# A change to a kernel

A Trainium2 kernel in Tile for eight cores. Each change is traced through the code before it is run; then its result is given, and at the end why.

## The inputs

From the reference program:

~~~python
D_MODEL = 1024
BATCH = 1
SEQ = 512
DEPTH = 2
N_A = DEPTH // 2
N_B = DEPTH - N_A
HG_HEADS = 8
HG_EXPAND = 128
HG_FDIM = HG_HEADS * HG_EXPAND
HG_HEAD_V = D_MODEL // HG_HEADS
HG_CHUNK = 64
DA_HEADS = 8
DA_HEAD_DIM = D_MODEL // (2 * DA_HEADS)
DA_V_DIM = 2 * DA_HEAD_DIM
DA_QDIM = DA_HEADS * 2 * DA_HEAD_DIM
DA_VDIM_TOTAL = DA_HEADS * DA_V_DIM
Q_BLOCK = 128
REL_BUCKETS = 32
REL_MAX_DIST = 128
D_FF = 2816
CONV_W = 3
EPS = 1e-6
kernel_name = 'yoco_hgrn2_diffattn_convffn'
_drawn_inputs = setup_float32
def setup_float32(seed: int = 0) -> dict:
    key = jax.random.key(0)
    ks = jax.random.split(key, 22)
    def nrm(k, shape, scale):
        return jax.random.normal(k, shape, jnp.float32) * scale
    def gain(k, shape):
        return 1.0 + nrm(k, shape, 0.02)
    D = D_MODEL
    return {
        'x': nrm(ks[0], (BATCH, SEQ, D), 1.0),
        'a_w_in': nrm(ks[1], (N_A, D, 3 * HG_FDIM + HG_HEADS * HG_HEAD_V), D ** -0.5),
        'a_w_out': nrm(ks[2], (N_A, HG_HEADS * HG_HEAD_V, D), (HG_HEADS * HG_HEAD_V) ** -0.5),
        'a_gnorm': gain(ks[3], (N_A, HG_HEADS * HG_HEAD_V)),
        'a_lb_logits': nrm(ks[4], (N_A + 1, HG_FDIM), 0.5),
        'b_w_q': nrm(ks[5], (N_B, D, DA_QDIM), D ** -0.5),
        'b_w_o': nrm(ks[6], (N_B, DA_VDIM_TOTAL, D), DA_VDIM_TOTAL ** -0.5),
        'b_lam_q1': nrm(ks[7], (N_B, DA_HEAD_DIM), 0.1),
        'b_lam_k1': nrm(ks[8], (N_B, DA_HEAD_DIM), 0.1),
        'b_lam_q2': nrm(ks[9], (N_B, DA_HEAD_DIM), 0.1),
        'b_lam_k2': nrm(ks[10], (N_B, DA_HEAD_DIM), 0.1),
        'b_subln': gain(ks[11], (N_B, DA_V_DIM)),
        'kv_norm': gain(ks[12], (D,)),
        'kv_w': nrm(ks[13], (D, DA_QDIM + DA_VDIM_TOTAL), D ** -0.5),
        'rel_table': nrm(ks[14], (REL_BUCKETS, DA_HEADS), 0.5),
        'norm_mix': gain(ks[15], (DEPTH, D)),
        'norm_ffn': gain(ks[16], (DEPTH, D)),
        'ffn_w_up': nrm(ks[17], (DEPTH, D, 2 * D_FF), D ** -0.5),
        'ffn_conv_w': nrm(ks[18], (DEPTH, CONV_W, 2 * D_FF), CONV_W ** -0.5),
        'ffn_conv_b': nrm(ks[19], (DEPTH, 2 * D_FF), 0.02),
        'ffn_w_down': nrm(ks[20], (DEPTH, D_FF, D), D_FF ** -0.5),
        'final_norm': gain(ks[21], (D,)),
    }
def setup_float32(seed=0):
    import zlib
    import numpy as np
    out = dict(_drawn_inputs(seed))
    spreads = {}
    factors = {'a_gnorm': 4.178,
     'b_lam_k1': 24.272,
     'b_lam_q2': 21.912,
     'b_lam_k2': 33.955,
     'b_subln': 24.53,
     'kv_norm': 4.083,
     'norm_ffn': 2.907,
     'final_norm': 7.537,
     'b_lam_q1': 8.0,
     'ffn_conv_b': 2.777}
    for name, (base, spread) in spreads.items():
        noise = np.random.default_rng([zlib.crc32(name.encode()), seed]).standard_normal(out[name].shape)
        drawn = base * np.exp(spread * noise) if base else spread * noise
        out[name] = __import__('jax').numpy.asarray(drawn.astype(out[name].dtype))
    for name, factor in factors.items():
        out[name] = (out[name] * factor).astype(out[name].dtype)
    return out
def setup_inputs():
    return {k: jnp.asarray(v).astype(jnp.bfloat16) for k, v in setup_float32(0).items()}
~~~

## The kernel

This version passes the check below. Parts that the changes do not touch are left out, as marked.

~~~python
import math
import numpy as np
import ml_dtypes
from concourse import mybir
import concourse.bass as bass
BF = mybir.dt.bfloat16
F32 = mybir.dt.float32
HF = mybir.dt.float16
U8 = mybir.dt.uint8
ALU = mybir.AluOpType
AF = mybir.ActivationFunctionType
AX = mybir.AxisListType
EPS = 1e-6
GROUPS = [list(range(8))]
LAMBDA_INIT = 0.8 - 0.6 * math.exp(-0.3 * 1)
NEG = -1e30
MS = (128, 128, 96)
R8 = ("core_a", "core_b", "hbm")
def input_shard_spec():
    return {
        "a_gnorm": (None, R8),
        "a_lb_logits": (None, R8),
        "norm_ffn": (None, R8),
        "a_w_out": (None, None, R8),
        "b_w_q": (None, None, R8),
        "b_w_o": (None, None, R8),
        "ffn_w_down": (None, R8, None),
        "rel_table": (None, R8),
    }
def _bucket(n):
    n = max(n, 0)
    if n < 16:
        return n
    v = np.log(np.float32(max(n, 1)) / np.float32(16)) / np.float32(math.log(128 / 16))
    return min(16 + int(np.float32(v) * np.float32(16)), 31)
def _consts():
    eye = np.eye(128, dtype=np.float32)
    anti = eye[::-1].copy()
    s = np.arange(128)
    mask = ((s[:, None] <= s[None, :]) & (s[:, None] // 64 == s[None, :] // 64)).astype(np.uint8)
    onehot = np.zeros((33, 640), np.float32)
    for m in range(640):
        rel = 511 - m
        onehot[_bucket(rel) if rel >= 0 else 32, m] = 1.0
    fold = np.zeros((128, 68), np.float32)
    for p in range(128):
        fold[p, 3 + 4 * (p % 16)] = 1.0
    place = np.zeros((128, 1920), np.float32)
    place[:, 896:1024] = eye
    m4 = (s[:64, None] // 4 == s[None, :64] // 4).astype(np.float32)
    b = lambda a: a.astype(ml_dtypes.bfloat16)
    return dict(eye=b(eye), anti=b(anti), mask=mask, onehot=b(onehot), fold=b(fold), place=b(place), m4=m4)
def kernel(tc, ins, outs):
    nc = tc.nc
    V, A, P, T, SP = nc.vector, nc.scalar, nc.gpsimd, nc.tensor, nc.sync
    C = {k: nc.inline_tensor(v, name="kc_" + k) for k, v in _consts().items()}
    rk = nc.sync.partition_id()
    rkp = nc.gpsimd.partition_id()
    ds = bass.ds
    out_flat = outs[0][0].flatten()
    with (
        tc.sbuf_pool(name="w", bufs=1) as wp,
        tc.sbuf_pool(name="a", bufs=1) as ap_,
        tc.sbuf_pool(name="t", bufs=2) as tp,
        tc.tile_pool(name="dr", bufs=1, space=bass.MemoryType.DRAM) as dr,
        tc.tile_pool(name="psm", bufs=4, space=bass.MemoryType.PSUM) as psm,
        tc.tile_pool(name="pss", bufs=4, space=bass.MemoryType.PSUM) as pss,
    ):
        def mm():
            return psm.tile([128, 512], F32, name="mm", tag="mm")
        def sm():
            return pss.tile([128, 512], F32, name="sm", tag="sm")
        def smb():
            return pss.tile([128, 1024], BF, name="smb", tag="sm")
        xsb = wp.tile([128, 4, 1024], BF, name="xsb", tag="e0")
        xv = ins["x"][0].rearrange("(n p) d -> p n d", p=128)
        ident = wp.tile([128, 128], BF, name="ident")
        stg = wp.tile([24, 128], BF, name="stg")
        stb = wp.tile([6, 128], BF, name="stb")
        stc = wp.tile([16, 352], BF, name="stc")
        win = wp.tile([128, 4, 8, 128], BF, name="win", tag="e2")
        wiv = ins["a_w_in"][0].rearrange("(k p) (s f) -> p s k f", p=128, s=4)
        anti = wp.tile([128, 128], BF, name="anti")
        onehot = wp.tile([33, 640], BF, name="onehot")
        tab = wp.tile([33, 1], BF, name="tab")
        V.memset(tab[:], NEG)
        mask = wp.tile([128, 128], U8, name="mask")
        ones = wp.tile([128, 128], BF, name="ones")
        onesf = wp.tile([128, 256], F32, name="onesf")
        negh = wp.tile([128, 4], F32, name="negh")
        xc = wp.tile([128, 4, 128], BF, name="xc")
        cw = ins["ffn_conv_w"][:, :, :].rearrange("l t (g c) -> (l t g) c", g=2)
        cb = ins["ffn_conv_b"][:, :].rearrange("l (g c) -> (l g) c", g=2)
        lamv = wp.tile([128, 4, 64], BF, name="lamv")
        kvw = ins["kv_w"][:, :].rearrange("d (s c) -> s d c", s=2)
        def wtile(name, tag=None):
            return wp.tile([128, 8, 128], BF, name=name, tag=tag or name)
        def colw(t, src):
            SP.dma_start(out=t[:], in_=src.rearrange("(k p) c -> p k c", p=128))
        wout, wk, wq, wv, wo = wtile("wout", "e3"), wtile("wk"), wtile("wq"), wtile("wv"), wtile("wo")
        wup = [wp.tile([128, 2, 8, 352], BF, name=f"wup{l}") for l in range(2)]
        wdn = [wp.tile([128, 3, 1024], BF, name="wdn0"), None]
        def load_up(l):
            uv = ins["ffn_w_up"][l].rearrange("(k p) (g c) -> p g k c", p=128, g=2)
            for g in range(2):
                SP.dma_start(out=wup[l][:, g], in_=uv[:, g, :, ds(rk * 352, 352)])
        def load_dn(l):
            for j, m in enumerate(MS):
                SP.dma_start(out=wdn[l][0:m, j], in_=ins["ffn_w_down"][l][j * 128 : j * 128 + m, :])
        def load_in(s_):
            SP.dma_start(out=win[:, s_], in_=wiv[:, s_, :, ds(rk * 128, 128)])
        A.dma_start(out=stg[0:16, :], in_=ins["norm_mix"][:, :].rearrange("l (k p) -> (l k) p", p=128))
        A.dma_start(out=stg[16:24, :], in_=ins["kv_norm"][:].rearrange("(k p) -> k p", p=128))
        A.dma_start(out=stb[1:3, :], in_=ins["a_lb_logits"][:, :])
        A.dma_start(out=stb[0:1, :], in_=ins["a_gnorm"][:, :])
        P.dma_start(out=stc[0:12, :], in_=cw[:, ds(rkp * 352, 352)])
        P.dma_start(out=stc[12:16, :], in_=cb[:, ds(rkp * 352, 352)])
        P.dma_start(out=stb[3:4, :], in_=ins["b_subln"][:, :])
        P.dma_start(out=stb[4:6, :], in_=ins["norm_ffn"][:, :])
        identh = wp.tile([128, 128], HF, name="identh")
        epsc = wp.tile([128, 1], F32, name="epsc")
        P.memset(epsc[:], EPS)
        econ = wp.tile([128, 2], F32, name="econ")
        P.memset(econ[:], math.e)
        P.memset(negh[:], -0.5)
        P.memset(ones[:], 1.0)
        P.memset(onesf[:], 1.0)
        SP.dma_start(out=ident[:], in_=C["eye"][:, :])
        with tc.manual_schedule(engines={mybir.EngineType.SP}):
            for n in range(2):
                SP.dma_start(out=xsb[:, n, :], in_=xv[:, n, :])
            load_in(1)
            for n in range(2, 4):
                SP.dma_start(out=xsb[:, n, :], in_=xv[:, n, :])
            load_in(0)
            load_in(2)
            SP.dma_start(out=mask[:], in_=C["mask"][:, :])
            load_in(3)
            SP.dma_start(out=xc[:], in_=xv[:, :, ds(rk * 128, 128)])
            colw(wout, ins["a_w_out"][0])
            load_up(0)
            load_dn(0)
            SP.dma_start(out=onehot[:], in_=C["onehot"][:, :])
            SP.dma_start(out=tab[0:32, :], in_=ins["rel_table"][:, :])
            SP.dma_start(out=anti[:], in_=C["anti"][:, :])
            for i, nm in enumerate(("b_lam_q1", "b_lam_k1", "b_lam_q2", "b_lam_k2")):
                SP.dma_start(out=lamv[:, i, :], in_=ins[nm][0:1, :].to_broadcast([128, 64]))
            colw(wk, kvw[0][:, ds(rk * 128, 128)])
            colw(wq, ins["b_w_q"][0])
            colw(wv, kvw[1][:, ds(rk * 128, 128)])
        fold = wp.tile([128, 68], BF, name="fold")
        m4 = wp.tile([64, 64], F32, name="m4")
        fgain = wp.tile([64, 256], BF, name="fgain")
        fg_src = ins["final_norm"][:].rearrange("(g c) -> g c", g=4)
        fg4 = wp.tile([4, 256], BF, name="fg4")
        sel4 = wp.tile([4, 64], BF, name="sel4")
        csel = nc.inline_tensor(
            (np.arange(4)[:, None] == (np.arange(64)[None, :] % 4)).astype(ml_dtypes.bfloat16), name="kc_sel4"
        )
        H2 = range(2)
        big = [[ap_.tile([128, 8, 256], HF, name=f"rx_{i}{h}") for h in H2] for i in range(5)]
        r_o, r_x1, r_y0, r_x2, r_o2 = big
        r_x3, r_f = r_x1, [r_y0[0], r_x2[0], r_y0[1], r_x2[1]]
        r_y1 = [t[:].rearrange("p (n g) c -> p n (g c)", n=2) for t in r_o]
        s_o, s_x1, s_x2, s_x3 = [[ap_.tile([128, 8, 2], F32, name=f"sx_{i}{h}") for h in H2] for i in range(4)]
        shared = [t for lst in (*big, s_o, s_x1, s_x2, s_x3) for t in lst]
        with tc.collective(replica_groups=GROUPS, shared_outs=[t[:] for t in shared], sems=28) as cc:
            free_sems = list(cc.sems)
            def xchg(dst, src, **pat):
                s = free_sems.pop(0)
                inc = cc.remote_dma_broadcast_einops(dst, src, remote_sem=s, **pat)
                cc.wait_inc(s, inc, acquire=[dst])
            def gather(dst, src):
                xchg(dst[:], src, repeat="R p f -> S p R f")
            def power(ss, n, dt=F32):
                r = tp.tile([128, n], dt, name=f"rs_r{n}", tag=f"rs_r{n}{dt}", bufs=4)
                P.tensor_tensor(r[:], ss, negh[:, 0:n], op=ALU.pow)
                return r
            def mean(ss, dim, n):
                t = tp.tile([128, n], F32, name=f"rs_t{n}", tag=f"rs_t{n}", bufs=3)
                V.tensor_scalar(t[:], ss, 1.0 / dim, EPS, op0=ALU.mult, op1=ALU.add)
                return t
            def bcast(r, n, name):
                ps = sm()
                for i in range(n):
                    T.matmul(ps[:, i * 128 : (i + 1) * 128], lhsT=r[:, i : i + 1].to_broadcast([128, 128]), rhs=ident[:], start=True, stop=True)
                rb = tp.tile([128, n * 128], F32, name=name, tag="rb", bufs=3)
                A.copy(rb[:], ps[:, 0 : n * 128])
                return rb
            def norm_a(recv, both=False):
                t = tp.tile([128, 2], F32, name="tot", tag="tot", bufs=3)
                V.reduce_sum(t[:], recv[:].rearrange("p r n -> p n r"), axis=AX.X)
                r = power(t[:], 2, HF)
                return r, t
            def send_ssq(dst, sq):
                ps = sm()
                for i in range(2):
                    T.matmul(ps[:, i : i + 1], lhsT=sq[:, i * 128 : (i + 1) * 128], rhs=ones[:, 0:1], start=True, stop=True)
                t = tp.tile([128, 2], F32, name="ssend", tag="ssend", bufs=4)
                V.tensor_scalar(t[:], ps[:, 0:2], 1.0 / 1024.0, EPS / 8.0, op0=ALU.mult, op1=ALU.add)
                gather(dst, t[:])
            vec = wp.tile([128, 128], F32, name="vec")
            col = lambda i: vec[:, i : i + 1]
            g0 = vec[:, 0:8]
            gn, subln = col(24), col(27)
            gf = [col(28), col(29)]
            vc = wp.tile([128, 3, 16], F32, name="vc")
            V.memset(vc[:], 0.0)
            convw = lambda l, j, t, g: vc[:, j, l * 6 + t * 2 + g : l * 6 + t * 2 + g + 1]
            convb = lambda l, j, g: vc[:, j, 12 + l * 2 + g : 13 + l * 2 + g]
            hT = wp.tile([128, 8, 512], HF, name="hT", tag="e1")
            ss0 = [tp.tile([128, 2], F32, name=f"ss0{h}", bufs=1) for h in H2]
            rst0, rb0 = [], []
            ld = tp.tile([128, 1], F32, name="ld", bufs=1)
            lt = tp.tile([128, 1], F32, name="lt", bufs=1)
            la = wp.tile([128, 2], F32, name="la")
            lan = wp.tile([128, 1], F32, name="lan")
            scm = []
            for n in range(4):
                s_ = ap_.tile([128, 128], BF, name=f"scm{n}")
                P.memset(s_[:], 0.0)
                scm.append(s_)
            uu = {}
            for j in range(3):
                u = ap_.tile([128, 2, 514], HF, name=f"u{j}")
                P.memset(u[:, :, 0:2], 0.0)
                uu[0, j] = uu[1, j] = u
            qz = [[ap_.tile([128, 256], HF, name=f"qz{h}{c}") for c in range(2)] for h in H2]
            for h in H2:
                for c in range(2):
                    P.memset(qz[h][c][64 * (1 - c) : 64 * (1 - c) + 64, :], 0.0)
            diag = {}
            def make_diag(l, j, g):
                d = diag[l, j, g] = wp.tile([128, 3, 128], BF, name=f"diag{l}{j}{g}")
                for t in range(3):
                    P.tensor_scalar(d[:, t, :], ident[:], convw(l, j, t, g), None, op0=ALU.mult)
            def proj(seg, h):
                ps = mm()
                for k in range(8):
                    T.matmul(ps[:, 0:256], lhsT=win[:, seg, k, :], rhs=hT[:, k, h * 256 : (h + 1) * 256], start=(k == 0), stop=(k == 7))
                return ps
            pts = {}
            def x_t(n):
                pts[n] = smb()
                ptv = pts[n][:].rearrange("p (k t) -> p k t", k=8)
                for k in range(8):
                    T.transpose(ptv[:, k, :], xsb[:, n, k * 128 : (k + 1) * 128], ident[:])
            def x_e(n):
                ptv = pts[n][:].rearrange("p (k t) -> p k t", k=8)
                o_ = hT[:, :, n * 128 : (n + 1) * 128]
                V.tensor_tensor(o_[:, 0:5], ptv[:, 0:5], g0[:, 0:5].unsqueeze(2).to_broadcast([128, 5, 128]), op=ALU.mult)
                for k in range(5, 8):
                    A.activation(o_[:, k], ptv[:, k], AF.Copy, scale=g0[:, k : k + 1])
            def x_s(n):
                sc = ss0[n // 2][:, n % 2 : n % 2 + 1]
                jk = tp.tile([128, 1024], BF, name="junk", tag="junk")
                if n % 2:
                    V.scalar_tensor_tensor(jk[:], xsb[:, n], 1.0, xsb[:, n], op0=ALU.mult, op1=ALU.mult, accum_out=sc)
                else:
                    A.activation(jk[:], xsb[:, n], AF.Square, accum_out=sc)
            r0h = []
            def x_norm(h):
                t = mean(ss0[h][:], 1024.0, 2)
                r16 = power(t[:], 2, HF)
                rst0.append(power(t[:], 2))
                r0h.append(r16)
            th, kk, qs, eq, ek, vv, zq, zg, sgl = [], [], [], [], [], [], [], [], []
            bcum = ap_.tile([128, 512], F32, name="bcum")
            bv_ = bcum[:].rearrange("p (c t) -> p c t", t=64)
            gd = tp.tile([128, 8], F32, name="gd", bufs=1)
            G = wp.tile([128, 8], F32, name="G")
            dmid = []
            def gate_f(h):
                ps = proj(1, h)
                rb0.append(bcast(r0h[h], 2, f"rb0{h}"))
                z = tp.tile([128, 256], F32, name="zf", tag="z", bufs=4)
                V.tensor_tensor(z[:], ps[:, 0:256], rb0[h][:], op=ALU.mult)
                t = ap_.tile([128, 256], F32, name=f"th{h}")
                A.activation(t[:], z[:], AF.Tanh, scale=0.5)
                th.append(t)
            def gate_k(h):
                k_ = ap_.tile([128, 256], HF, name=f"kk{h}")
                V.tensor_scalar(k_[:], th[h][:], lan[:], la[:, 0:1], op0=ALU.mult, op1=ALU.add)
                kk.append(k_)
            zps = {}
            def in_zm(seg, h):
                zps[seg, h] = proj(seg, h)
            def in_ze(seg, h, lst):
                ps = zps[seg, h]
                z = ap_.tile([128, 256], F32, name=f"z{seg}{h}", tag=f"z{seg}{h}")
                V.tensor_tensor(z[:], ps[:, 0:256], rb0[h][:], op=ALU.mult)
                lst.append(z)
            def in_v(h):
                ps = mm()
                for n in range(2):
                    for k in range(8):
                        t0 = h * 256 + n * 128
                        T.matmul(ps[:, n * 128 : (n + 1) * 128], lhsT=hT[:, k, t0 : t0 + 128], rhs=win[:, 2, k, :], start=(k == 0), stop=(k == 7))
                vps_[h] = ps
            vps_ = {}
            def out_v(h):
                ps = vps_[h]
                for n in range(2):
                    v_ = ap_.tile([128, 128], HF, name=f"vv{h}{n}")
                    A.activation(v_[:], ps[:, n * 128 : (n + 1) * 128], AF.Copy, scale=rst0[h][:, n : n + 1])
                    vv.append(v_)
            lfs = []
            def decay_ln(h):
                lf = tp.tile([128, 256], F32, name="lf", tag="lf")
                A.activation(lf[:], th[h][:], AF.Ln, scale=la[:, 0:1], bias=la[:, 1:2])
                lfs.append(lf)
            def decay_scan(h):
                V.tensor_tensor_scan(
                    bcum[:, h * 256 : (h + 1) * 256], onesf[:], lfs[h][:],
                    0.0 if h == 0 else bcum[:, 255:256], op0=ALU.mult, op1=ALU.add,
                )
            def decay_mid(h):
                d = tp.tile([128, 256], F32, name="dd", tag="dd")
                cs = slice(4 * h, 4 * h + 4)
                V.tensor_tensor(d[:].rearrange("p (c t) -> p c t", t=64), bv_[:, cs, :], bv_[:, cs, 31:32].to_broadcast([128, 4, 64]), op=ALU.subtract)
                V.tensor_scalar(d[:], d[:], 85.0, -85.0, op0=ALU.min, op1=ALU.max)
                dmid.append(d)
                a0, a1 = (0, 3) if h == 0 else (3, 7)
                V.tensor_tensor(gd[:, a0:a1], bv_[:, a0 + 1 : a1 + 1, 31], bv_[:, a0:a1, 31], op=ALU.subtract)
            def decay_exp(h):
                d = dmid[h]
                a0, a1 = (0, 3) if h == 0 else (3, 7)
                e2 = ap_.tile([128, 256], BF, name=f"ek{h}")
                A.activation(e2[:], d[:], AF.Exp, scale=-1.0)
                A.activation(G[:, a0:a1], gd[:, a0:a1], AF.Exp)
                e1 = ap_.tile([128, 256], BF, name=f"eq{h}")
                A.activation(e1[:], d[:], AF.Exp)
                eq.append(e1)
                ek.append(e2)
            def silu_q(h):
                q_ = ap_.tile([128, 256], HF, name=f"qs{h}")
                A.activation(q_[:], zq[h][:], AF.Silu)
                qs.append(q_)
            def silu_g(h):
                sg = ap_.tile([128, 256], HF, name=f"sgl{h}")
                A.activation(sg[:], zg[h][:], AF.Silu)
                sgl.append(sg)
            x0 = wp.tile([128, 512], F32, name="x0")
            xg0 = wp.tile([128, 512], F32, name="xg0")
            def own_x():
                pt = smb()
                for n in range(4):
                    T.transpose(pt[:, n * 128 : (n + 1) * 128], xc[:, n, :], ident[:])
                A.copy(x0[:], pt[:, 0:512])
                A.activation(xg0[:], pt[:, 0:512], AF.Copy, scale=gf[0])
            state = [None, None]
            qe, ke, hops, sbs, kts = {}, {}, {}, {}, {}
            def recur_k(h):
                ke[h] = tp.tile([128, 256], BF, name="ke", tag="ke")
                V.tensor_tensor(ke[h][:], kk[h][:], ek[h][:], op=ALU.mult)
            def recur_t(h):
                for n in range(2):
                    pk = smb()
                    T.transpose(pk[:, 0:128], ke[h][:, n * 128 : (n + 1) * 128], ident[:])
                    kt = kts[2 * h + n] = tp.tile([128, 128], BF, name="kt", tag="kt")
                    V.tensor_copy(kt[:], pk[:, 0:128])
            def recur_s(gnn):
                recur_c(2 * gnn)
                recur_c(2 * gnn + 1)
            def recur_c(gc):
# ... lines 366 to 370 left out
                    U = tp.tile([128, 128], F32, name="U", tag="U", bufs=7)
# ... lines 372 to 376 left out
                    Sb = sbs[gc] = tp.tile([128, 128], BF, name="Sb", tag="Sb", bufs=7)
                    A.activation(Sb[:], U[:], AF.Copy, scale=G[:, gc : gc + 1])
            def recur_q(h):
                qe[h] = tp.tile([128, 256], BF, name="qe", tag="qe")
                V.tensor_tensor(qe[h][:], qs[h][:], eq[h][:], op=ALU.mult)
                hops[h] = mm()
                ps = scp[h] = sm()
                for n in range(2):
                    sl = slice(n * 128, (n + 1) * 128)
                    T.matmul(ps[:, sl], lhsT=ke[h][:, sl], rhs=qe[h][:, sl], start=True, stop=True)
            scp = {}
            def recur_m(h):
                for n in range(2):
                    V.copy_predicated(scm[2 * h + n][:], mask[:], scp[h][:, n * 128 : (n + 1) * 128])
            def recur_o(h):
                ops = hops[h]
                for n in range(2):
                    gnn = 2 * h + n
                    sl = slice(n * 128, (n + 1) * 128)
                    T.matmul(ops[:, sl], lhsT=vv[gnn][:], rhs=scm[gnn][:], start=True, stop=False)
                    for c in range(2):
                        gc = 2 * gnn + c
                        if gc > 0:
                            cs = slice(n * 128 + c * 64, n * 128 + c * 64 + 64)
                            T.matmul(ops[:, cs], lhsT=sbs[gc - 1][:], rhs=qe[h][:, cs], start=False, stop=(c == 1))
            def recur_out(h):
                og = ap_.tile([128, 256], HF, name=f"og{h}", tag=f"og{h}")
                V.scalar_tensor_tensor(og[:], hops[h][:, 0:256], gn, sgl[h][:], op0=ALU.mult, op1=ALU.mult)
                gather(r_o[h], og[:])
                sq = tp.tile([128, 256], BF, name="sq", tag="sq")
                A.activation(sq[:], hops[h][:, 0:256], AF.Square)
                return lambda: send_ssq(s_o[h], sq)
            vecb = wp.tile([128, 24], F32, name="vecb")
            def foldw(w, c0):
                for k in range(0, 8, 2):
                    P.tensor_tensor(w[:, k : k + 2, :].bitcast(HF), w[:, k : k + 2, :], vecb[:, c0 + k : c0 + k + 2].unsqueeze(2).to_broadcast([128, 2, 128]), op=ALU.mult)
            x1 = [ap_.tile([128, 256], F32, name=f"x1{h}") for h in H2]
            rbo, xs1 = {}, {}
            def mix_norm(h):
                rbo[h] = norm_a(s_o[h])[0]
            def mix(h, mid=None):
                ps = mm()
                for k in range(8):
                    T.matmul(ps[:, 0:256], lhsT=wout[:, k, :], rhs=r_o[h][:, k, :], start=(k == 0), stop=(k == 7))
                if mid:
                    mid()
                rb = bcast(rbo[h], 2, f"rbo{h}")
                t1 = tp.tile([128, 256], F32, name="t1", tag="t1")
                V.tensor_tensor(t1[:], ps[:, 0:256], rb[:], op=ALU.mult)
                xs = xs1[h] = ap_.tile([128, 256], HF, name=f"xs1{h}")
                V.scalar_tensor_tensor(xs[:], t1[:], gf[0], xg0[:, h * 256 : (h + 1) * 256], op0=ALU.mult, op1=ALU.add)
                gather(r_x1[h], xs[:])
                return t1
            def mix_x(h, t1):
                V.tensor_tensor(x1[h][:], t1[:], x0[:, h * 256 : (h + 1) * 256], op=ALU.add)
                sq = tp.tile([128, 256], BF, name="sq", tag="sq")
                A.activation(sq[:], x1[h][:], AF.Square)
                return lambda: send_ssq(s_x1[h], sq)
            rbf, hhs = {}, {}
            def ffn_norm(l, h, rs):
                rbf[l, h] = norm_a(rs)[0]
            ups = {}
            def up(l, h, j, g, ev=True):
                m = MS[j]
                rx = (r_x1, r_x3)[l][h]
                if g == 0:
                    ups[j] = mm()
                psv = ups[j][:].rearrange("p (g t) -> p g t", g=2)
                if g == 1 and j == 0:
                    rbf[l, h] = bcast(rbf[l, h], 2, f"rbf{l}{h}")
                for k in range(8):
                    T.matmul(psv[0:m, g, :], lhsT=wup[l][:, g, k, j * 128 : j * 128 + m], rhs=rx[:, k, :], start=(k == 0), stop=(k == 7))
                if g == 1 and ev:
                    up_e(l, h, j)
            def up_e(l, h, j):
                    m = MS[j]
                    psv = ups[j][:].rearrange("p (g t) -> p g t", g=2)
                    u, rb = uu[l, j], rbf[l, h]
                    V.tensor_tensor(u[0:m, :, 2 + h * 256 : 258 + h * 256], psv[0:m], rb[0:m].unsqueeze(1).to_broadcast([m, 2, 256]), op=ALU.mult)
            def conv(l, h, j, pe=False):
                m, u = MS[j], uu[l, j]
                t0 = h * 256
                hj = ap_.tile([128, 256], HF, name=f"hh{l}{h}{j}", tag=f"hh{h}{j}")
                hhs[l, h, j] = hj
                sg = tp.tile([128, 256], HF, name="sgf", tag="sgf", bufs=3)
                cp = sm()
                cpv = cp[:].rearrange("p (g t) -> p g t", g=2)
                for g in range(2 if pe else 1):
                    for t in range(3):
                        T.matmul(cpv[0:m, g, :], lhsT=diag[l, j, g][0:m, t, 0:m], rhs=u[0:m, g, t0 + t : t0 + t + 256], start=(t == 0), stop=(t == 2))
                if pe:
                    A.activation(sg[0:m], cpv[0:m, 0, :], AF.Silu, bias=convb(l, j, 0)[0:m])
                    V.scalar_tensor_tensor(hj[0:m], cpv[0:m, 1, :], convb(l, j, 1)[0:m], sg[0:m], op0=ALU.add, op1=ALU.mult)
                    return
                c = tp.tile([128, 256], F32, name="cv", tag="cv", bufs=3)
                cl = tp.tile([128, 256], HF, name="cl", tag="cl", bufs=3)
                A.activation(c[0:m], u[0:m, 1, t0 : t0 + 256], AF.Identity, scale=convw(l, j, 0, 1)[0:m], bias=convb(l, j, 1)[0:m])
                for t in (1, 2):
                    o_ = cl if t == 2 else c
                    V.scalar_tensor_tensor(o_[0:m], u[0:m, 1, t0 + t : t0 + t + 256], convw(l, j, t, 1)[0:m], c[0:m], op0=ALU.mult, op1=ALU.add)
                A.activation(sg[0:m], cpv[0:m, 0, :], AF.Silu, bias=convb(l, j, 0)[0:m])
                V.tensor_tensor(hj[0:m], cl[0:m], sg[0:m], op=ALU.mult)
            x2 = [ap_.tile([128, 256], F32, name=f"x2{h}") for h in H2]
            ysa = wp.tile([128, 2, 8, 256], HF, name="ysa", tag="e0")
            pd0 = {}
            def down0_a(h, mid=None):
                pd0[h] = [mm() for _ in range(4)]
                for s2 in range(4):
                    if mid and s2 == 2:
                        mid()
                    psv = pd0[h][s2][:].rearrange("p (g t) -> p g t", g=2)
                    for si in range(2):
                        for j in (0, 1):
                            c0 = (2 * s2 + si) * 128
                            T.matmul(psv[:, si, :], lhsT=wdn[0][0 : MS[j], j, c0 : c0 + 128], rhs=hhs[0, h, j][0 : MS[j]], start=(j == 0 and si == 0), stop=False)
# ... lines 492 to 504 left out
            bt = wp.tile([128, 512], BF, name="bt")
            brow = wp.tile([1, 640], BF, name="brow")
            nlam = wp.tile([128, 1], F32, name="nlam")
            sgain = wp.tile([128, 1], F32, name="sgain")
            def attn_params():
                for c0, w_ in ((0, 512), (512, 128)):
                    ps = sm()
                    T.matmul(ps[0:1, 0:w_], lhsT=tab[:], rhs=onehot[:, c0 : c0 + w_], start=True, stop=True)
                    V.tensor_copy(brow[:, c0 : c0 + w_], ps[0:1, 0:w_])
                bdr = dr.tile([1, 640], BF, name="bdr")
                SP.dma_start(out=bdr[:], in_=brow[:])
                base = bdr[:]
                SP.dma_start(out=bt[:], in_=bass.AP(tensor=base.tensor, offset=base.offset, ap=[[1, 128], [1, 512]]))
            ls = tp.tile([128, 2], F32, name="ls", bufs=1)
            le = tp.tile([128, 2], F32, name="le", bufs=1)
            def attn_lam_a():
                lp = tp.tile([128, 2, 64], F32, name="lp", bufs=1)
                lv4 = lamv[:].rearrange("p (a b) c -> p a b c", b=2)
                V.tensor_tensor(lp[:], lv4[:, :, 0, :], lv4[:, :, 1, :], op=ALU.mult)
                V.reduce_sum(ls[:], lp[:], axis=AX.X)
                V.tensor_scalar(sgain[:], subln, 1.0 - LAMBDA_INIT, 0.0, op0=ALU.mult, op1=ALU.add)
            lsc = wp.tile([128, 1], F32, name="lsc")
            leps = wp.tile([128, 1], F32, name="leps")
            def attn_lam_b():
                P.tensor_tensor(le[:], econ[:], ls[:], op=ALU.pow)
            def attn_lam_c():
                P.tensor_tensor(nlam[:], le[:, 1:2], le[:, 0:1], op=ALU.subtract)
                P.tensor_scalar(nlam[:], nlam[:], LAMBDA_INIT, 0.0, op0=ALU.subtract, op1=ALU.add)
                P.tensor_tensor(leps[:], nlam[:], nlam[:], op=ALU.mult)
                P.tensor_scalar(leps[:], leps[:], 1.0, 0.0, op0=ALU.add, op1=ALU.add)
                P.tensor_tensor(lsc[:], leps[:], negh[:, 0:1], op=ALU.pow)
                P.tensor_tensor(nlam[:], nlam[:], lsc[:], op=ALU.mult)
                P.tensor_tensor(leps[:], lsc[:], lsc[:], op=ALU.mult)
                P.tensor_scalar(leps[:], leps[:], EPS, 1e-30, op0=ALU.mult, op1=ALU.max)
            def sum0(h):
# ... lines 540 to 542 left out
                xs = ap_.tile([128, 256], HF, name=f"xs2{h}")
                V.tensor_tensor(xs[:], ps[:, 0:256], x1[h][:], op=ALU.add)
                gather(r_x2[h], xs[:])
                def rest():
                    V.tensor_tensor(x2[h][:], ps[:, 0:256], x1[h][:], op=ALU.add)
                    sq = tp.tile([128, 256], BF, name="sq", tag="sq")
                    A.activation(sq[:], x2[h][:], AF.Square)
                    return lambda: send_ssq(s_x2[h], sq)
                return rest
            kT = wp.tile([128, 512], HF, name="kT")
# ... lines 553 to 555 left out
            WKV = {}
            def attn_norm(h):
                ra[h] = norm_a(s_x2[h], True)
            akq = {}
            def attn_k(h):
                rx = r_x2[h]
                wk_ = wk[:].bitcast(HF)
                ps = akq[h] = mm()
                for k in range(8):
                    T.matmul(ps[:, 0:256], lhsT=wk_[:, k, :], rhs=rx[:, k, :], start=(k == 0), stop=(k == 7))
            def attn_q(h):
                rx = r_x2[h]
                wq_ = wq[:].bitcast(HF)
                ps = akq[h]
                for k in range(8):
                    T.matmul(ps[:, 256:512], lhsT=wq_[:, k, :], rhs=rx[:, k, :], start=(k == 0), stop=(k == 7))
            rav = {}
            rbq = {}
            def attn_bc(h):
                r16, t_ = ra[h]
                rbq[h] = bcast(r16, 2, f"rba{h}")
                rav[h] = power(t_[:], 2)
            def attn_kqe(h):
                ps, rb = akq[h], rbq[h]
                for c in range(2):
                    pr = slice(64 * c, 64 * c + 64)
                    V.tensor_tensor(qz[h][c][pr, :], ps[pr, 256:512], rb[pr, :], op=ALU.mult)
                V.tensor_tensor(kT[:, h * 256 : (h + 1) * 256], ps[:, 0:256], rb[:], op=ALU.mult)
            avp = {}
            def attn_pv(h):
                rx = r_x2[h]
                ps = avp[h] = sm()
                for n in range(2):
                    for k in range(8):
                        T.matmul(ps[:, n * 128 : (n + 1) * 128], lhsT=rx[:, k, n * 128 : (n + 1) * 128], rhs=wv[:].bitcast(HF)[:, k, :], start=(k == 0), stop=(k == 7))
            def attn_pve(h):
                for n in range(2):
                    v_ = ap_.tile([128, 128], HF, name=f"av{h}{n}")
                    A.activation(v_[:], avp[h][:, n * 128 : (n + 1) * 128], AF.Copy, scale=rav[h][:, n : n + 1])
                    av.append(v_)
            sav = {}
            def attn_s(h, n):
                i = 2 * h + n
                W = (i + 1) * 128
                sps = [mm(), mm()]
                mx = tp.tile([128, 2], F32, name="mx", tag="mx")
                l_ = tp.tile([128, 2], F32, name="l_", tag="l_")
                pe = []
                for c in range(2):
# ... lines 605 to 607 left out
                    p_ = tp.tile([128, 512], HF, name=f"pe{c}", tag=f"pe{c}")
# ... lines 609 to 611 left out
            def attn_t(h, n):
                attn_dg(h, n)
                attn_tm(h, n)
            def attn_dg(h, n):
                pe, l_ = sav[h, n]
                dg = [tp.tile([128, 128], HF, name=f"dg{c}", tag=f"dg{c}") for c in range(2)]
                rl = tp.tile([128, 2], F32, name="rl", tag="rl")
                V.reciprocal(rl[:], l_[:])
                V.tensor_scalar(dg[0][:], identh[:], rl[:, 0:1], lsc[:], op0=ALU.mult, op1=ALU.mult)
                V.tensor_scalar(dg[1][:], identh[:], rl[:, 1:2], nlam[:], op0=ALU.mult, op1=ALU.mult)
                sav[h, n] = pe, dg
            def attn_tm(h, n):
                i = 2 * h + n
                W = (i + 1) * 128
# ... lines 626 to 628 left out
                    js = slice(j * 128, (j + 1) * 128)
                    for c in range(2):
                        T.matmul(aps[:, js], lhsT=pe[c][:, js], rhs=dg[c][:], start=(c == 0), stop=(c == 1))
                aT = tp.tile([128, 512], HF, name="aT", tag="aT")
                h_ = W if i == 0 else W // 2
                V.tensor_copy(aT[:, 0:h_], aps[:, 0:h_])
                if h_ < W:
                    A.copy(aT[:, h_:W], aps[:, h_:W])
                sav[h, n] = aT
            def attn_v(h, n):
                i = 2 * h + n
                aT = sav[h, n]
                if n == 0:
                    avo[h] = sm()
                for j in range(i + 1):
                    T.matmul(avo[h][:, n * 128 : (n + 1) * 128], lhsT=av[j][:], rhs=aT[:, j * 128 : (j + 1) * 128], start=(j == 0), stop=(j == i))
            aosq = {}
            def attn_osq(h):
                sq = aosq[h] = tp.tile([128, 256], BF, name="sq", tag="sq")
                A.activation(sq[:], avo[h][:, 0:256], AF.Square)
            def attn_out(h):
                o = avo[h][:, 0:256]
                sq = aosq[h]
                ps = sm()
                T.matmul(ps[:, 0:256], lhsT=ones[:], rhs=sq[:], start=True, stop=True)
                lg = tp.tile([128, 256], F32, name="lg", tag="lg")
                A.activation(lg[:], ps[:, 0:256], AF.Ln, scale=1.0 / 128.0, bias=leps[:])
                A.activation(lg[:], lg[:], AF.Exp, scale=-0.5)
                og = ap_.tile([128, 256], HF, name=f"og2{h}")
                V.scalar_tensor_tensor(og[:], o, sgain[:], lg[:], op0=ALU.mult, op1=ALU.mult)
                gather(r_o2[h], og[:])
            def attn_x(h):
                g2 = ap_.tile([128, 256], F32, name=f"xg2{h}", tag=f"z3{h}")
                A.activation(g2[:], x2[h][:], AF.Copy, scale=gf[1])
                xg2[h] = g2
            def attn_proj(h):
                ps = mm()
                for k in range(8):
                    T.matmul(ps[:, 0:256], lhsT=wo[:, k, :], rhs=r_o2[h][:, k, :], start=(k == 0), stop=(k == 7))
                xs = ap_.tile([128, 256], HF, name=f"xs3{h}")
                V.scalar_tensor_tensor(xs[:], ps[:, 0:256], gf[1], xg2[h][:], op0=ALU.mult, op1=ALU.add)
                gather(r_x3[h], xs[:])
                def rest():
                    xb = ap_.tile([128, 256], HF, name=f"x3b{h}")
                    V.tensor_tensor(xb[:], ps[:, 0:256], x2[h][:], op=ALU.add)
                    x3b[h] = xb
                    sq = tp.tile([128, 256], BF, name="sq", tag="sq")
                    A.activation(sq[:], xb[:], AF.Square)
                    return lambda: send_ssq(s_x3[h], sq)
                return rest
            ysb = wp.tile([128, 2, 2, 1024], HF, name="ysb", tag="e1")
            def down1(h):
                ys = ysb[:, h]
                m = MS[2]
                pd = {}
                def lead(n, c):
                    cs = slice(c * 512, (c + 1) * 512)
                    ts = slice(n * 128, (n + 1) * 128)
                    ps = pd[n, c] = mm()
                    T.matmul(ps[:], lhsT=x3b[h][:, ts], rhs=place[:, cs], start=True, stop=False)
                    for j in range(2):
                        T.matmul(ps[:], lhsT=hhs[1, h, j][0 : MS[j], ts], rhs=wdn[1][0 : MS[j], j, cs], start=False, stop=False)
                def last(n, c):
                    cs = slice(c * 512, (c + 1) * 512)
                    ts = slice(n * 128, (n + 1) * 128)
                    T.matmul(pd[n, c][:], lhsT=hhs[1, h, 2][0:m, ts], rhs=wdn[1][0:m, 2, cs], start=False, stop=True)
                    if c:
                        A.copy(ys[:, n, cs], pd[n, c][:])
                        xchg(r_y1[h][:, n, :], ys[:, n, :], rearrange="R (S i) c -> S (R i) c")
                    else:
                        V.tensor_copy(ys[:, n, cs], pd[n, c][:])
                return lead, last
            fin = {}
            def final_a(q):
                h, n = divmod(q, 2)
                ps = sm()
                for g in range(4):
                    T.matmul(ps[0:64, 0:256], lhsT=fold[:, 3 - g : 67 - g], rhs=r_y1[h][:, n, g * 256 : (g + 1) * 256], start=(g == 0), stop=(g == 3))
                jk = tp.tile([64, 256], BF, name="jk3", tag="jk3")
                fs = tp.tile([64, 1], F32, name="fs", tag="fs")
                A.activation(jk[:], ps[0:64, 0:256], AF.Square, accum_out=fs[:])
                fin[q] = ps, fs
            def final_b(q, act):
                ps, fs = fin[q]
                rf = tp.tile([64, 1], F32, name="fr", tag="fr")
                fin[q] = ps, rf
                p2 = sm()
                T.matmul(p2[0:64, 0:1], lhsT=m4[:], rhs=fs[:], start=True, stop=True)
                if act:
                    A.activation(rf[:], p2[0:64, 0:1], AF.Ln, scale=1.0 / 1024.0, bias=epsc[0:64])
                    A.activation(rf[:], rf[:], AF.Exp, scale=-0.5)
                else:
                    t = tp.tile([64, 1], F32, name="ft", tag="ft")
                    V.tensor_scalar(t[:], p2[0:64, 0:1], 1.0 / 1024.0, EPS, op0=ALU.mult, op1=ALU.add)
                    P.tensor_tensor(rf[:], t[:], negh[0:64, 0:1], op=ALU.pow)
            def final_c(q):
                ps, rf = fin[q]
                fo = ap_.tile([64, 256], HF, name=f"fo{q}")
                V.scalar_tensor_tensor(fo[:].bitcast(BF), ps[0:64, 0:256], rf[:], fgain[:], op0=ALU.mult, op1=ALU.mult)
                xchg(r_f[q][0:64], fo[:], repeat="R p f -> S p R f")
                SP.dma_start(
                    out=out_flat.rearrange("(q r p c) -> q p r c", q=4, r=8, p=64)[q], in_=r_f[q][0:64].bitcast(BF)
                )
            wsrc = wp.tile([128, 512], BF, name="wsrc")
            V.memset(wsrc[:], 0.0)
            def warm(n):
                ps = mm()
                for i in range(n):
                    T.matmul(ps[:], lhsT=ident[:], rhs=wsrc[:], start=True, stop=True)
            def conv_cols():
                vps = smb()
                for j, m in enumerate(MS):
                    T.transpose(vps[0:m, j * 16 : j * 16 + 16], stc[:, j * 128 : j * 128 + m], ident[0:16, 0:16])
                V.tensor_copy(vc[:, 0:2, :].rearrange("p j c -> p (j c)"), vps[:, 0:32])
                V.tensor_copy(vc[0:96, 2, :], vps[0:96, 32:48])
            def param_cols():
                vps = smb()
                T.transpose(vps[:, 0:24], stg[:], ident[0:24, 0:24])
                V.tensor_copy(vec[:, 0:24], vps[:, 0:24])
                P.tensor_copy(identh[:], ident[:])
            def param_cols2():
                vps = smb()
                T.transpose(vps[:, 0:6], stb[:], ident[0:6, 0:6])
                V.tensor_copy(vec[:, 24:30], vps[:, 0:6])
                V.tensor_tensor(ld[:], col(25), col(26), op=ALU.subtract)
                A.activation(lt[:], ld[:], AF.Tanh, scale=0.5)
                V.tensor_scalar(la[:, 0:1], lt[:], -0.25, 0.25, op0=ALU.mult, op1=ALU.add)
                V.tensor_scalar(la[:, 1:2], la[:, 0:1], -1.0, 1.0, op0=ALU.mult, op1=ALU.add)
                V.tensor_scalar(lan[:], la[:, 0:1], -1.0, 0.0, op0=ALU.mult, op1=ALU.add)
            def kv_gain():
                V.tensor_copy(vecb[:], vec[:, 0:24])
                V.tensor_scalar(vecb[:, 8:16], vecb[:, 8:16], 0.125, 0.0, op0=ALU.mult, op1=ALU.add)
            def late_loads():
                V.tensor_copy(wo[0:1, 0, 0:1], xs1[1][0:1, 0:1])
                colw(wo, ins["b_w_o"][0])
                load_up(1)
                load_dn(1)
                SP.dma_start(out=place[:], in_=C["place"][:, ds((7 - rk) * 128, 1024)])
                SP.dma_start(out=fold[:], in_=C["fold"][:, :])
                SP.dma_start(out=m4[:], in_=C["m4"][:, :])
                SP.dma_start(out=fg4[:], in_=fg_src)
                SP.dma_start(out=sel4[:], in_=csel[:, :])
            ET = mybir.EngineType
            with tc.manual_schedule(engines={ET.PE, ET.DVE, ET.Activation, ET.Pool, ET.SP}):
                param_cols()
                x_t(0)
                x_t(1)
                x_s(0)
                x_e(0)
                x_s(1)
                x_e(1)
                x_norm(0)
                x_t(2)
                x_t(3)
                x_s(2)
                x_e(2)
                x_s(3)
                x_e(3)
                x_norm(1)
                gate_f(0)
                gate_f(1)
                param_cols2()
                kv_gain()
                A.preload_act_table_set("natural_log_exp_and_others")
                in_zm(0, 0)
                conv_cols()
                for j in range(3):
                    make_diag(0, j, 0)
                for j in range(2):
                    make_diag(1, j, 0)
                in_ze(0, 0, zq)
                gate_k(0)
                in_zm(0, 1)
                decay_ln(0)
                decay_scan(0)
                decay_mid(0)
                in_ze(0, 1, zq)
                gate_k(1)
                decay_ln(1)
                in_v(0)
                in_v(1)
                decay_scan(1)
                out_v(0)
                decay_exp(0)
                out_v(1)
                recur_k(0)
                in_zm(3, 0)
                in_zm(3, 1)
                decay_mid(1)
                recur_t(0)
                decay_exp(1)
                A.preload_act_table_set("silu_and_others")
                in_ze(3, 0, zg)
                silu_q(0)
                recur_s(0)
                recur_q(0)
                recur_c(2)
                silu_g(0)
                recur_m(0)
                recur_o(0)
                recur_k(1)
                in_ze(3, 1, zg)
                recur_t(1)
                silu_q(1)
                q0 = recur_out(0)
                recur_c(3)
                silu_g(1)
                own_x()
                recur_c(4)
                recur_c(5)
                q0()
                recur_q(1)
                recur_s(3)
                recur_m(1)
                recur_o(1)
                mix_norm(0)
                q1 = recur_out(1)
                t10 = mix(0, q1)
                q0 = mix_x(0, t10)
                warm(3)
                mix_norm(1)
                t11 = mix(1, q0)
                ffn_norm(0, 0, s_x1[0])
                q1 = mix_x(1, t11)
                up(0, 0, 0, 0)
                q1()
                attn_params()
                attn_lam_a()
                attn_lam_b()
                up(0, 0, 0, 1)
                ffn_norm(0, 1, s_x1[1])
                foldw(wk, 16)
                foldw(wq, 8)
                foldw(wv, 16)
                attn_lam_c()
                place = wp.tile([128, 1024], BF, name="place", tag="e3")
                wdn[1] = wp.tile([128, 3, 1024], BF, name="wdn1", tag="e2")
                late_loads()
                up(0, 0, 1, 0)
                conv(0, 0, 0)
                up(0, 0, 1, 1)
                up(0, 0, 2, 0)
                conv(0, 0, 1)
                up(0, 0, 2, 1)
                up(0, 1, 0, 0)
                conv(0, 0, 2)
                up(0, 1, 0, 1)
                down0_a(0)
                down0_b(0)
                make_diag(1, 2, 0)
                make_diag(1, 2, 1)
                up(0, 1, 1, 0)
                conv(0, 1, 0)
                up(0, 1, 1, 1)
                up(0, 1, 2, 0)
                conv(0, 1, 1)
                q0 = sum0(0)()
                up(0, 1, 2, 1)
                q0()
                down0_a(1, lambda: (attn_norm(0), conv(0, 1, 2)))
                A.preload_act_table_set("natural_log_exp_and_others")
                down0_b(1)
                attn_bc(0)
                attn_k(0)
                attn_q(0)
                attn_kqe(0)
                attn_pv(0)
                q1 = sum0(1)
                attn_pve(0)
                attn_s(0, 0)
                attn_s(0, 1)
                q1 = q1()
                attn_t(0, 0)
                q1()
                attn_k(1)
                attn_t(0, 1)
                attn_x(0)
                attn_norm(1)
                attn_q(1)
                attn_v(0, 0)
                attn_v(0, 1)
                attn_osq(0)
                attn_bc(1)
                attn_kqe(1)
                attn_pv(1)
                attn_out(0)
                attn_pve(1)
                attn_s(1, 0)
                attn_s(1, 1)
                warm(3)
                attn_dg(1, 0)
                q0 = attn_proj(0)
                attn_tm(1, 0)
                warm(2)
                attn_dg(1, 1)
                q0 = q0()
                attn_tm(1, 1)
                attn_v(1, 0)
                q0()
                warm(1)
                attn_v(1, 1)
                attn_osq(1)
                warm(1)
                ffn_norm(1, 0, s_x3[0])
                attn_out(1)
                attn_x(1)
                A.preload_act_table_set("silu_and_others")
                up(1, 0, 0, 0)
                up(1, 0, 0, 1)
                up(1, 0, 1, 0)
                q1 = attn_proj(1)
                conv(1, 0, 0)
                ps = sm()
                T.matmul(ps[0:64, 0:256], lhsT=sel4[:], rhs=fg4[:], start=True, stop=True)
                V.tensor_copy(fgain[:], ps[0:64, 0:256])
                up(1, 0, 1, 1)
                q1 = q1()
                up(1, 0, 2, 0)
                q1()
                conv(1, 0, 1)
                up(1, 0, 2, 1)
                ffn_norm(1, 1, s_x3[1])
                up(1, 1, 0, 0)
                conv(1, 0, 2)
                up(1, 1, 0, 1)
                lead, last = down1(0)
                lead(0, 0)
                lead(0, 1)
                last(0, 0)
                last(0, 1)
                lead(1, 0)
                last(1, 0)
                lead(1, 1)
                last(1, 1)
                up(1, 1, 1, 0)
                conv(1, 1, 0)
                up(1, 1, 1, 1)
                final_a(0)
                up(1, 1, 2, 0)
                conv(1, 1, 1)
                final_b(0, False)
                up(1, 1, 2, 1)
                final_a(1)
                final_c(0)
                lead, last = down1(1)
                conv(1, 1, 2, True)
                A.preload_act_table_set("natural_log_exp_and_others")
                lead(0, 0)
                final_b(1, False)
                lead(0, 1)
                last(0, 0)
                last(0, 1)
                final_c(1)
                lead(1, 0)
                last(1, 0)
                lead(1, 1)
                last(1, 1)
                for q in (2, 3):
                    final_a(q)
                    final_b(q, True)
                    final_c(q)
~~~

## The check

Each version is built for the chip and then run in the instruction-level simulator with its race detector on. The run must end, and the outputs must be finite and agree with the reference within bounds. A version can fail by a data race, a semaphore race, a deadlock, NaN or inf, wrong values, a read of memory that it has not written, or a refusal by the build. The simulator fills memory that was never written with NaN and refuses most reads of bytes that still belong to an earlier tile. Tile gives a tile its slot at its first write; tiles of one tag take their slots in the order in which the code first writes them, while other ready work may be reordered; a deadlock over slots is found when the kernel is built.

## Change 1, to the kernel above

~~~diff
--- before.py
+++ after.py
@@ -147,7 +147,6 @@
                 SP.dma_start(out=lamv[:, i, :], in_=ins[nm][0:1, :].to_broadcast([128, 64]))
             colw(wk, kvw[0][:, ds(rk * 128, 128)])
             colw(wq, ins["b_w_q"][0])
-            colw(wv, kvw[1][:, ds(rk * 128, 128)])
         fold = wp.tile([128, 68], BF, name="fold")
         m4 = wp.tile([64, 64], F32, name="m4")
         fgain = wp.tile([64, 256], BF, name="fgain")
@@ -759,7 +758,8 @@
                 V.tensor_copy(vecb[:], vec[:, 0:24])
                 V.tensor_scalar(vecb[:, 8:16], vecb[:, 8:16], 0.125, 0.0, op0=ALU.mult, op1=ALU.add)
             def late_loads():
-                V.tensor_copy(wo[0:1, 0, 0:1], xs1[1][0:1, 0:1])
+                V.tensor_copy(wv[0:1, 0, 0:1], xs1[1][0:1, 0:1])
+                colw(wv, kvw[1][:, ds(rk * 128, 128)])
                 colw(wo, ins["b_w_o"][0])
                 load_up(1)
                 load_dn(1)
@@ -840,30 +840,32 @@
                 recur_q(1)
                 recur_s(3)
                 recur_m(1)
+                mix_norm(0)
+                t10 = mix(0)
                 recur_o(1)
-                mix_norm(0)
                 q1 = recur_out(1)
-                t10 = mix(0, q1)
                 q0 = mix_x(0, t10)
-                warm(3)
+                q1()
+                q0()
+                warm(2)
                 mix_norm(1)
-                t11 = mix(1, q0)
                 ffn_norm(0, 0, s_x1[0])
+                up(0, 0, 0, 0)
+                t11 = mix(1)
+                up(0, 0, 0, 1)
                 q1 = mix_x(1, t11)
-                up(0, 0, 0, 0)
                 q1()
                 attn_params()
                 attn_lam_a()
                 attn_lam_b()
-                up(0, 0, 0, 1)
                 ffn_norm(0, 1, s_x1[1])
                 foldw(wk, 16)
                 foldw(wq, 8)
-                foldw(wv, 16)
                 attn_lam_c()
                 place = wp.tile([128, 1024], BF, name="place", tag="e3")
                 wdn[1] = wp.tile([128, 3, 1024], BF, name="wdn1", tag="e2")
                 late_loads()
+                foldw(wv, 16)
                 up(0, 0, 1, 0)
                 conv(0, 0, 0)
                 up(0, 0, 1, 1)
~~~

### Trace

1. The diff in order.
 - SP block: `colw(wv, ...)` goes from the early loads (buffer wv, own tag).
 - `late_loads`: the one-element V write moves from wo to wv, then wv's load, then wo's.
 - Body: `mix_norm(0)` and `mix(0)` go ahead of `recur_o(1)`. `q1()` and `q0()` are called directly, `warm(3)` becomes `warm(2)`, `up(0,0,0,0)` goes ahead of `mix(1)`, and `up(0,0,0,1)` follows it. Tags mm, sm, t1, sq, rb, rs_r2, tot and ssend are touched, with the gather semaphores.
 - `foldw(wv, 16)` goes below `late_loads()`.

2. Is wv written before it is read? The first write is `V.tensor_copy(wv[0:1, 0, 0:1], xs1[1][0:1, 0:1])`, an SBUF-to-SBUF copy with a cast, legal on the vector engine. xs1[1] is written in `mix(1)`, above `late_loads()`. The DMA then overwrites all [128,8,128] of wv, ordered by the overlap on that element. `foldw(wv, 16)` follows in program order, and its first read is of the DMA's bytes. The consumer `attn_pv(0)` reads the bitcast HF form much later. `vecb` comes from `kv_gain`, far above. The order load, fold, matmul holds.

3. Does wo lose something with its gate? Its tag is its own, so no earlier tile holds the slot. Its DMA fills all 1024 elements per partition, and `attn_proj(0)` is the first reader. The gate delayed a load and protected no bytes. SP still meets wv's gated DMA first, so wo goes out after it.

4. Slots e3 and e2: `place` takes wout's slot, `wdn[1]` win's. wout's last reader is the matmul loop of `mix(1)`, still above `late_loads()`. win's last reader is `in_zm(3,1)`. Their releases wait on nothing later.

5. Can the mm ring (4 slots) block? `hops[1] = mm()` is called in `recur_q(1)`, but its first write is in `recur_o(1)`, now after mix(0)'s first matmul. The write order is zps30, zps31, hops0, mix0, hops1, warm, ups[0], mix1, ups[1].
 - mix0 needs the slot of a tile four back; its reader stands earlier.
 - hops1 follows zps30, read in `in_ze(3,0)`. warm follows zps31, read in `in_ze(3,1)`.
 - ups[0] follows hops0, read by og and the Square of `recur_out(0)`.
 - mix1 follows mix0, read by t1's multiply. ups[1] follows hops1, read in `recur_out(1)`.
 Every release precedes the claim in each queue's order. ups[0] stays open across mix1 in another bank, and its g=0 group has stopped before g=1's start clears bits.

6. Does sq (2 slots) jam? The tiles are recur_out(0)'s, recur_out(1)'s, mix_x(0)'s and mix_x(1)'s. The third needs the first, read by the `q0()` called before `recur_q(1)`. The second and third are now live together, exactly two. The fourth needs the second, read by `q1()`, which precedes it.

7. The other rings. t1 (2): t10 is read by `mix_x(0)` before t11. rb (3): rb0[0], rb0[1], rbo0, rbo1, rbf00 keep their order, since `mix(1)`'s bcast still precedes that of `up(0,0,0,1)`; rbo1 replaces rb0[0], whose last reader is `in_ze(3,0)`, and rbf00 replaces rb0[1]. rs_r2 HF (4) holds rbo1 and rbf00 together. tot (3) is freed by each `power`. In sm, scp[1] is read by `recur_m(1)` before mix(0)'s bcast. ssend (4) has room. `recur_c` is partly left out, but every call to it precedes the moved lines.

8. Is a remote value awaited before it is sent?
 - `mix_norm(0)` reads s_o[0], sent by the first `q0()`; mix(0) reads r_o[0], sent in `recur_out(0)`. Both sends stand above.
 - `mix_norm(1)` reads s_o[1], sent by `q1()` just above. `ffn_norm(0,0)` reads s_x1[0], sent by `q0()`.
 - `up(0,0,0,0)` reads r_x1[0], gathered in mix(0); mix(1) reads r_o[1], gathered in `recur_out(1)`.
 All eight cores run this order, so no cycle arises. After `q1 = mix_x(1, t11)` the closure is called; none is dropped or called twice.

9. Semaphores: the gathers change order, not number, and each pops its own entry from `free_sems` identically on every core. The reused r_x1 and r_o are rewritten only by later exchanges, whose inputs need contributions made after those reads.

10. Pool: `foldw(wv)` may hold that queue until wv lands. wv's DMA needs the V copy, hence mix(1), whose Pool inputs (`power` for rbo1) are above; no loop closes. The values computed are the same.

11. Weighing: no fault was found. The riskiest access is the fold of the late wv, closed by the program order of gate, DMA and fold on overlapping bytes; next is the sq ring at exactly two live tiles, closed by `q1()` before `mix_x(1, t11)`. A pass is forecast.

Verdict before the run: it passes the check (chance of passing: 90 in 100).

### Result

The version passed the check.

## Why change 1 passed

A near version read memory that it had not written, or went out of bounds:

~~~text
concourse.bass_interp.WorkerFailure: Worker process crashed during simulation: 2 (exit code 1), 3 (exit code 1), 4 (exit code 1), 5 (exit code 1), 6 (exit code 1), 7 (exit code 1), 8 (exit code 1)
Worker 2 raised RuntimeError: Attempt to read data for sbuf tensor wv_134 (id: 24) accessed memory that's uninitialized
(The other workers' errors are in this exception's `raised`, and on stderr.)
~~~

From that version to this one:

~~~diff
--- before.py
+++ after.py
@@ -862,9 +862,9 @@
                 foldw(wk, 16)
                 foldw(wq, 8)
-                foldw(wv, 16)
                 attn_lam_c()
                 place = wp.tile([128, 1024], BF, name="place", tag="e3")
                 wdn[1] = wp.tile([128, 3, 1024], BF, name="wdn1", tag="e2")
                 late_loads()
+                foldw(wv, 16)
                 up(0, 0, 1, 0)
                 conv(0, 0, 0)
~~~

The change takes `colw(wv, kvw[1][:, ds(rk * 128, 128)])` out of the early SP loads and puts it into `late_loads()`. From then on wv has no contents until that call. `foldw(wv, 16)` reads `w[:, k : k + 2, :]` of wv and writes the result back in place, so it has to stand after the load in program order. Tile derives its dependencies from the accesses in the order in which the code writes them, and an earlier read does not wait for a later write.

Here the order holds: `V.tensor_copy(wv[0:1, 0, 0:1], ...)`, then the DMA over the whole of wv, then `foldw(wv, 16)` directly below `late_loads()`. The matmuls of `attn_pv(0)` come later still.

The near version differs only in having `foldw(wv, 16)` above `late_loads()`. Its fold was then the first access to wv, and the simulator answered "sbuf tensor wv_134 ... accessed memory that's uninitialized". In the kernel before the change the same early fold was safe because wv was loaded with wk and wq at the start.

The reordering of `mix(0)`, `recur_o(1)`, `mix(1)` and `up(0, 0, 0, 0)` also passed. Each send still stands above the norm or projection that reads it, and `q1()` still frees the sq tile before `mix_x(1, t11)`.

On a chip. No chip run of this version is shown, and a pass in the simulator leaves that open.

The trace in hindsight. Step 2 decided it: it asked who writes wv before `foldw(wv, 16)` and closed the question with gate, DMA and fold in program order, the very order whose reversal failed in the near version. Step 11 named that access as the riskiest. The pass settles the rings of steps 5 to 7 and the sends of step 8 for the simulator. Step 7 rested partly on left-out lines of `recur_c`, as it said.

To carry over. When a load is moved later in a Tile kernel, look for every in-place operation on that buffer, such as a weight fold, and check that it too now stands below the load in program order.
